# A change to a kernel

A Trainium2 kernel in raw Bass for eight cores. Each change is traced through the code before it is run; then its result is given, and at the end why.

## The inputs

From the reference program:

~~~python
D_MODEL = 2048
BATCH = 8
SEQ = 2048
DEPTH = 2
N_A_LAYERS = DEPTH // 2
N_B_LAYERS = DEPTH - N_A_LAYERS
NH_A = 8
DK_A = D_MODEL // 2 // NH_A
DV_A = D_MODEL // NH_A
QK_A = NH_A * DK_A
V_A = NH_A * DV_A
CONV_A = 4
CHUNK = 64
A_IN_COLS = 2 * QK_A + 3 * V_A + 2 * NH_A
NH_B = 16
DH_B = 128
W_B = NH_B * DH_B
QBLOCK = 128
ALPHA = (2.0 * DEPTH) ** 0.25
BETA = (8.0 * DEPTH) ** -0.25
LN_EPS = 1e-5
kernel_name = "yoco_mlstm_stickbreaking_hybrid"
def setup_inputs(seed: int = 0) -> dict:
    key = jax.random.key(seed)
    ks = jax.random.split(key, 16)
    f32 = jnp.float32
    nrm = lambda k, shape: jax.random.normal(k, shape, f32)
    x = nrm(ks[0], (BATCH, SEQ, D_MODEL))
    a_w_in = nrm(ks[1], (N_A_LAYERS, D_MODEL, A_IN_COLS)) * D_MODEL ** -0.5
    i_bias = 0.1 * nrm(ks[2], (N_A_LAYERS, NH_A))
    f_bias = jnp.linspace(3.0, 6.0, NH_A, dtype=f32)[None, :] + 0.1 * nrm(ks[3], (N_A_LAYERS, NH_A))
    a_gate_b = jnp.concatenate([i_bias, f_bias], axis=-1)
    a_conv_w = nrm(ks[4], (N_A_LAYERS, CONV_A, 2 * QK_A)) * CONV_A ** -0.5
    a_conv_b = 0.01 * nrm(ks[5], (N_A_LAYERS, 2 * QK_A))
    a_head_g = 1.0 + 0.02 * nrm(ks[6], (N_A_LAYERS, V_A))
    a_w_out = nrm(ks[7], (N_A_LAYERS, V_A, D_MODEL)) * (V_A ** -0.5) * BETA
    a_ln_g = 1.0 + 0.02 * nrm(ks[8], (N_A_LAYERS, D_MODEL))
    a_ln_b = 0.02 * nrm(ks[9], (N_A_LAYERS, D_MODEL))
    kv_w = nrm(ks[10], (D_MODEL, 2 * W_B)) * D_MODEL ** -0.5
    b_w_in = nrm(ks[11], (N_B_LAYERS, D_MODEL, 2 * W_B)) * D_MODEL ** -0.5
    b_w_out = nrm(ks[12], (N_B_LAYERS, W_B, D_MODEL)) * (W_B ** -0.5) * BETA
    b_ln_g = 1.0 + 0.02 * nrm(ks[13], (N_B_LAYERS, D_MODEL))
    b_ln_b = 0.02 * nrm(ks[14], (N_B_LAYERS, D_MODEL))
    return {"x": x, "a_w_in": a_w_in, "a_gate_b": a_gate_b, "a_conv_w": a_conv_w, "a_conv_b": a_conv_b,
            "a_head_g": a_head_g, "a_w_out": a_w_out, "a_ln_g": a_ln_g, "a_ln_b": a_ln_b,
            "kv_w": kv_w, "b_w_in": b_w_in, "b_w_out": b_w_out, "b_ln_g": b_ln_g, "b_ln_b": b_ln_b}
~~~

## The kernel

This version passes the check below. Parts that the changes do not touch are left out, as marked.

~~~python
import contextlib
import math
import numpy as np
import concourse.bass as bass
import concourse.mybir as mybir
from concourse.bass_utils import run_bass_kernel_spmd
F32 = mybir.dt.float32
BF16 = mybir.dt.bfloat16
AF = mybir.ActivationFunctionType
ALU = mybir.AluOpType
AX = mybir.AxisListType
S = 2048
D = 2048
KC = 16
NT = 16
NH_A = 8
NH_B = 16
NN = NH_A * NT
# ... lines 19 to 22 left out
K = 1024
SCALE = 128.0 ** -0.5
# ... lines 25 to 31 left out
class Plan:
# ... lines 33 to 46 left out
        self.busy, self.ring, self.slots = {}, 0, 19
        self.build()
    def e(self, *a):
        self.ev.append(a)
# ... lines 51 to 56 left out
    def qk_block(self, h, w, tb, first=False):
# ... lines 58 to 66 left out
        self.pend.append(j)
        if tb == 3 and 2 <= h < NH_A - 2:
            self.e("ldqk", h + 2, w)
        yield None
    def flush_silu(self):
        while self.pend:
            j = self.pend.pop(0)
            self.sil.append(j)
            self.e("silu", j)
    def abreast(self, gens):
        for _ in range(4):
            for g in gens:
                next(g)
    def g_tile(self, m, first=False):
        self.gbank.append(self.bank() if first else (1, 7)[m % 2])
        for c in range(0, KC, 4):
            self.e("g", m, c, c + 4)
            if c + 4 < KC:
                yield None
        self.slot[m] = x = min(y for y in range(self.slots) if y not in self.busy)
        self.busy[x] = m
        self.slotof.setdefault(x, []).append(m)
        self.e("gx", m)
        yield None
    def v_tile(self, m, first=False):
        self.vbank.append(self.bank() if first else 2)
        for c in range(0, KC, 8):
            self.e("v", m, c, c + 8)
            if c + 8 < KC:
                yield None
        self.e("vx", m)
        yield None
    def gv_stream(self):
# ... lines 100 to 106 stand in the diff
                    self.e("ldwoa", 2, -1)
    def free_slots(self, low):
        return max((self.slotof[x][-1] for x in self.slotof if x >= low), default=-1) if not any(x >= low for x in self.busy) else None
    def qk_stream(self):
        for h in range(2, NH_A):
            for tb in range(4):
                for w in range(2):
                    yield from self.qk_block(h, w, tb)
        self.e("ldwoa", 3, -1)
    def out_stream(self, X):
        o = self.out[X]
        for t in range(NT):
            self.ldx(X, t)
            self.e("needmid", X, t)
# ... lines 121 to 126 stand in the diff
            self.ldx(X, t + 1)
            for nb in range(4):
                q = 4 * t + nb
                self.ombank[X].append(o["banks"][q % len(o["banks"])])
                for c in range(0, KC, 4):
                    self.e("om", X, q, c, c + 4)
                    if c + 4 < KC:
                        yield None
                was, o["ev"] = o["ev"], q
                if was is not None:
                    self.e("ev", X, was)
                if not o["defer"] or nb == 3:
                    self.e("ev", X, q)
                    o["ev"] = None
                if nb in (1, 2) and o["fin"]:
                    self.finish(X, *o["fin"].pop(0))
                if nb == 2:
                    self.ldx(X, t + 2)
                if nb < 3:
                    yield None
            if X == "A" and self.xtp:
                self.e("xt", self.xtp.pop(0))
            self.e("norm", X, t)
            o["fin"] = [(t, 0), (t, 1)]
            if t == NT - 1:
                for f in o["fin"]:
                    self.finish(X, *f)
            yield None
    def finish(self, X, t, hf):
        i, q = t % 3, self.out[X]["q"]
        self.yst[X][t, hf] = (q, f"{X}y{i}{hf}{q}", self.nth(f"{X}y{i}{hf}{q}"))
        self.e("fin", X, t, hf)
        if X == "A" and hf == 1:
            self.xtp.append(t)
    def ldx(self, X, t):
        o = self.out[X]
        if t >= NT or t <= o["loaded"] or t > o["maxx"]:
# ... lines 164 to 169 left out
    def ld_mid(self, t):
        if t < NT and t > self.midl:
            self.midl = t
            self.e("ldmid", t)
# ... lines 174 to 190 left out
                order = [(0, 0), (0, 1), (0, 2), (1, 0), (1, 1), (1, 2), (0, 3), (1, 3)] + order[8:]
            for k, tb in order:
                j = len(self.pj)
                self.pj.append((h, "KQVZ"[k], tb))
                self.pjbank.append(self.pbank[j % len(self.pbank)])
                for c in range(0, KC, 4):
                    self.e("pj", j, c, c + 4)
                    if c + 4 < KC:
                        yield None
                if tb == 3:
                    self.ldwr(4 * h + k + 4)
                self.e("px", j)
                yield None
                if k == 3 and h == NH_B - 1 and tb < 2:
                    self.e("preload", tb)
                if k == 3 and tb == 3:
                    yield h
    def ldwr(self, u):
        if u < 64:
            self.e("ldwr", u)
    def bpull(self, n):
        for _ in range(n):
            if self.bdone >= NH_B - 1:
                return
            got = next(self.bstream, None)
            if got is not None:
                self.bdone = got
    def build(self):
        e = self.e
        self.out = {X: dict(banks=[1, 2, 3, 7] if X == "A" else [4, 5], ev=None, fin=[], defer=False, loaded=-1,
                            maxx=0 if X == "A" else NT, q="sp") for X in "AB"}
        self.xtp, self.midl = [], -1
        self.gst = {"done": -1, "loaded": 1, "used": -1}
# ... lines 224 to 231 stand in the diff
                e("gif", tb)
                self.flush_silu()
            else:
                e("gif", tb)
                if tb == 3:
                    e("gate1")
                for x, (h, w) in enumerate(heads):
                    for _ in self.qk_block(h, w, tb, True):
                        pass
                    if x:
                        was = self.pend.pop(0)
                        self.sil.append(was)
                        e("silu", was)
                    if tb == 3 and x < 3:
# ... lines 246 to 251 stand in the diff
                e("ldqk", 2, 0)
                e("ldqk", 2, 1)
                e("ldqk", 3, 0)
                e("ldqk", 3, 1)
            tiles = range(4 * tb, 4 * tb + 4)
            if tb == 0:
                self.abreast([self.g_tile(m, True) for m in tiles])
                gens = [self.v_tile(m, True) for m in tiles]
                for _ in range(2):
                    for g in gens:
                        next(g)
            else:
                for m in tiles:
                    for _ in self.g_tile(m, True):
                        pass
                    if m == 13:
                        e("gate5")
# ... lines 269 to 274 stand in the diff
        for i in range(2):
            e("ktr", i)
        e("sc", 0)
        e("kp", 0)
        given = 0
        for n in range(NN + 1):
            want = min(672, (516 * (n + 1)) // 100 if n < 100 else 516 + 6 * (n - 99)) - given
            given += want
            def fill(x):
                for _ in range(x):
                    next(gvs, None)
            if n + 1 < NN:
                e("sc", n + 1)
            if given < 672 or want:
                fill(want // 2)
            else:
                self.opfill("A", 1)
            if n + 1 < NN:
                e("kp", n + 1)
            if n < NN:
                e("st", n)
            if n >= 1:
                e("ob", n - 1)
            if given < 672 or want:
                fill(want - want // 2)
            else:
                self.opfill("A", 4 if n < NN else 3)
            if n >= 1:
                e("oc", n - 1)
            if n < NN:
                e("oa", n)
                del self.busy[self.slot[n]]
            self.flush_silu()
            if n >= 4:
                next(qks, None)
                next(qks, None)
            if n >= NN - 2 and n < NN:
# ... lines 312 to 320 stand in the diff
                    e("ldwoa", nb, self.free_slots(low))
                    self.slots = low
                    del woa[nb]
            if n == 120:
                self.ld_mid(0)
                self.ldx("A", 0)
            if n == 125:
                e("ldln", "A")
        assert not woa and given == 672
        self.bdone, self.bstream = -1, self.proj_stream()
        self.pbank = [4, 5, 1, 2, 3, 6]
        self.out["A"]["banks"] = [1, 2, 3, 7, 6, 4, 5]
        self.out["A"]["maxx"] = NT
        self.ldwr(0)
        self.ldwr(1)
        self.pull("A", 100000)
        self.ldwr(2)
        self.ldwr(3)
        self.bpull(24)
        e("xt", self.xtp.pop(0))
        self.bpull(8)
        self.pbank = [4, 5, 6]
        e("crossinit")
        while self.bdone < 0:
            self.bpull(1)
        last = False
        oB = self.out["B"]
        oB["defer"], oB["q"] = True, "pool"
        for k in range(NUN + 2):
            quota = 0
            if k < NUN:
                h = UNITS[k][0]
                while self.bdone < h:
# ... lines 354 to 370 left out
            elif last:
# ... lines 372 to 420 left out
        oB["defer"], oB["q"] = False, "sp"
# ... lines 422 to 428 left out
silu ACT has a q/k block in QT or KT
# ... lines 430 to 438 left out
gm POOL has an o/z tile's product times the head norm's scale
hg DVE has halved the scale of a head's norm
sc PE has a chunk's scores
stm DVE has a chunk's weighted scores
kp ACT has a chunk's weighted keys
num PE has a chunk's numerators
st PE has a chunk's state update
c32 DVE has the new state
cb ACT has the new state in bf16
oa DVE steps of a chunk's head norm, six each
rs POOL has a chunk's root
mk ACT has a chunk's mixed tile
pj PE has a cross projection block in its bank
pk ACT has moved a K, Q or V block
# ... lines 453 to 476 left out
        self.eng, self.sem, self.seen = eng, sem, {}
    def wait_ge(self, name, v):
        if v > self.seen.get(name, 0):
            self.seen[name] = v
            self.eng.wait_ge(self.sem(name), v)
def build():
# ... lines 483 to 489 left out
    a_g = dt_in("a_g", [NH_A, 128, KC, 512])
    a_v = dt_in("a_v", [NH_A, 128, KC, 256])
# ... lines 492 to 502 left out
    mid_a = nc.dram_tensor("mid_a", [NT, 128, D], BF16).ap()
    mid_b = nc.dram_tensor("mid_b", [4, 128, KC, 512], BF16).ap()
    plan = Plan()
    with contextlib.ExitStack() as es:
        M = es.enter_context(nc.sbuf_tensor("M", [128, 207 * 512], BF16))
# ... lines 508 to 510 left out
        def sem(name):
            if name not in sems:
                sems[name] = es.enter_context(nc.semaphore("s_" + name))
            return sems[name]
        for line in SEMS.split("\n"):
            if line:
                sem(line.split()[0])
        def mv(lo, cols, dt=BF16):
            nb = cols * (2 if dt == BF16 else 4)
            ap = M[:, lo // 2:(lo + nb) // 2]
            return ap if dt == BF16 else ap.bitcast(dt)
        class Bump:
            def __init__(self, lo, hi):
                self.p, self.hi = lo, hi
            def __call__(self, cols, dt=BF16):
                lo = self.p
                self.p += (cols * (2 if dt == BF16 else 4) + 31) // 32 * 32
                assert self.p <= self.hi, (self.p, self.hi)
                return mv(lo, cols, dt)
        def w16(lo, cols):
            return mv(lo, KC * cols).rearrange("p (c n) -> p c n", c=KC)
        al = Bump(205 * K + 640, 207 * K)
        IDB = al(128)
        MASKC = al(128, F32)
        STATS = [al(24, F32) for i in range(2)]
        MV = [al(2, F32) for i in range(2)]
        LS = [al(4, F32) for i in range(2)]
        NH = al(1, F32)
        XTv = mv(0, 4 * KC * 512).rearrange("p (b c j) -> p b c j", b=4, c=KC)
        WAG = [w16((64 + 24 * i) * K, 512) for i in range(2)]
        WAV = [w16((80 + 24 * i) * K, 256) for i in range(2)]
        WQK = [w16((112 + 4 * i) * K, 128) for i in range(4)]
        QT = mv(160 * K, 8 * 512).rearrange("p (b j) -> p b j", b=8)
        KT = mv(168 * K, 8 * 512).rearrange("p (b j) -> p b j", b=8)
        al = Bump(176 * K, 205 * K + 640)
        UB = [al(515, F32) for i in range(2)]
        ACC = [al(512, F32) for i in range(2)]
        VX = [al(VW) for i in range(4)] + [mv(160 * K - 1600 * (i + 1), VW) for i in range(15)]
# ... lines 549 to 556 stand in the diff
        STM = [al(128) for i in range(2)]
        KP = [al(128) for i in range(2)]
        WW = al(128, F32)
        FL = al(128, F32)
        DB = al(128, F32)
        PRT = al(80, F32)
        HALO = al(12, F32).rearrange("p (s k) -> p s k", s=4)
        Z3 = al(4, F32)
        BST = [al(6, F32) for i in range(2)]
        BMV = [al(2, F32) for i in range(2)]
        SS = [al(8, F32) for i in range(2)]
        al = Bump(128 * K, 160 * K - 15 * 1600)
        WGI = al(KC * 16).rearrange("p (c n) -> p c n", c=KC)
        ID32 = al(128, F32)
        ONE32 = al(128, F32)
        GB = al(16, F32)
        GI = al(128, F32)
        SPF = al(128, F32)
        BP = al(128, F32)
        AA = al(128, F32)
        TMP = al(128, F32)
        SMX = al(2, F32)
        ROW = al(512, F32)[0:1, :].rearrange("p (a b) -> p a b", a=4)
        SCN = al(3 * 136, F32)[0:1, :]
        SD0, SD1, SR2 = (SCN[:, 136 * i:136 * (i + 1)] for i in range(3))
# ... lines 582 to 588 stand in the diff
        VVs = [mv(144 * K + 4 * K * i, S).rearrange("p (t n) -> p t n", t=NT) for i in range(2)]
        VT = mv(152 * K, S)
        MS = [mv(156 * K + K * i, 512) for i in range(3)]
        SZ = [mv(80 * K + 2 * K * i, 512, F32) for i in range(NSZ)]
        al = Bump(176 * K, 205 * K + 640)
        U = [al(514, F32) for i in range(NU)]
        P = [al(514, F32) for i in range(NP)]
        A = [al(512) for i in range(6)] + [mv((106 + i) * K, 512) for i in range(4)]
        atl = [(al.p + 31) // 32 * 32, 160 * K, 164 * K]
        AT = [mv(lo, 2048).rearrange("p (j q) -> p j q", j=4) for lo in atl]
        al.p = atl[0] + 4 * K
        ZM = al(514)
        ZZ = al(2)
        WOBL = [64, 68, 72, 76, 90, 94, 98, 102, 120, 124, 144, 152, 112, 116, 168, 172]
        WOB = [mv(lo * K, 4 * 512).rearrange("p (c n) -> p c n", c=4) for lo in WOBL]
        MIDG = [w16(16 * i * K, 512) for i in range(2)]
        SCR = {"A": [[mv(lo, D // 2, F32) for lo in los] for los in
                     ((176 * K, 180 * K), (160 * K, 164 * K), (184 * K + 512, 188 * K + 512))],
               "B": [[mv(lo * K, D // 2, F32) for lo in los] for los in ((48, 52), (56, 60), (128, 136))]}
        LNG = {"A": mv(88 * K, D, F32), "B": mv(32 * K, D, F32)}
        LNB = {"A": mv(96 * K, D, F32), "B": mv(40 * K, D, F32)}
        XB = [mv((104 + 4 * i) * K, D) for i in range(2)]
        def sts(n):
            return n + 1 - (n + 1) // NT
        def kqv(j):
            return sum(kind != "Z" for _, kind, _ in plan.pj[:j + 1])
        def ms_before(z):
            return z // 3 - (z == 63)
        pjord = {p: j for j, p in enumerate(plan.pj)}
        kqvs = [kqv(j) for j in range(len(plan.pj))]
        zs_ = [j + 1 - kqvs[j] for j in range(len(plan.pj))]
        def before(m):
            x = plan.slotof[plan.slot[m]]
# ... lines 622 to 624 left out
        def blk(n):
            h, t = n // NT, n % NT
            return h, t, (4 * h + t // 4) % 8, slice((t % 4) * 128, (t % 4 + 1) * 128), t * 8 + h
        def tensor():
            pe, P_ = Engine(nc.tensor, sem), nc.tensor
            held = {}
            def take(bank, kind, x):
# ... lines 632 to 635 left out
                elif was == "ca":
                    pe.wait_ge("ca", y)
                elif was == "g":
                    pe.wait_ge("ge", y + 1)
                elif was == "v":
                    pe.wait_ge("ve", y + 1)
                elif was == "sc":
                    pe.wait_ge("stm", y + 1)
                elif was == "num":
                    pe.wait_ge("oa", 6 * y + 5)
                elif was == "st":
                    pe.wait_ge("c32", sts(y))
                elif was in ("omA", "omB"):
                    pe.wait_ge(was[2] + "ev", 2 * y + 1)
                elif was == "pj":
# ... lines 651 to 654 left out
                elif was == "fz":
                    pe.wait_ge("us", y + 1)
                elif was == "mix":
                    pe.wait_ge("mx", y + 1)
                elif was == "tp":
# ... lines 660 to 662 left out
            def qk(j, lo, hi):
# ... lines 664 to 666 left out
                if lo == 0:
# ... lines 668 to 670 left out
                for c in range(lo, hi):
# ... lines 672 to 704 left out
            def g(m, lo, hi):
                h, t = m // NT, m % NT
                bank = plan.gbank[m]
                if lo == 0:
# ... lines 709 to 711 left out
                for c in range(lo, hi):
# ... lines 713 to 718 left out
            def v(m, lo, hi):
                h, t = m // NT, m % NT
                bank = plan.vbank[m]
                if lo == 0:
                    take(bank, "v", m)
                    if h:
                        pe.wait_ge(f"d_wav{h % 2}", 16 * ((h + 1) // 2))
                for c in range(lo, hi):
                    if h == 0:
                        pe.wait_ge(f"d_v0{c // 8}", 16)
                    mm = P_.matmul(PS[bank][:, 0:256], lhsT=XTv[:, t // 4, c, (t % 4) * 128:(t % 4 + 1) * 128],
                                   rhs=WAV[h % 2][:, c, :], start=(c == 0), stop=(c == KC - 1))
                if hi == KC:
                    mm.then_inc(sem("vp"), 1)
            def sc(n):
                h, t, b, sl, col = blk(n)
                take(0, "sc", n)
                for w in range(2):
                    pe.wait_ge("silu", silord[plan.qkord[h, w, t // 4]] + 1)
                P_.matmul(PS[0][:, 0:128], lhsT=KT[:, b, sl], rhs=QT[:, b, sl], start=True, stop=True).then_inc(sem("sc"), 1)
            def st(n):
                h, t, b, sl, col = blk(n)
                nb = 4 + n % 2
                take(nb, "num", n)
                pe.wait_ge("stm", n + 1)
                pe.wait_ge("ve", n + 1)
                pe.wait_ge("iv", 2)
                mm = P_.matmul(PS[nb][:, 0:257], lhsT=STM[n % 2], rhs=VX[plan.slot[n]], start=True, stop=(t == 0))
                if t > 0:
                    pe.wait_ge("cb", sts(n - 1))
                    mm = P_.matmul(PS[nb][:, 0:257], lhsT=QT[:, b, sl], rhs=CB, start=False, stop=True)
                mm.then_inc(sem("num"), 1)
                if t < NT - 1:
                    take(6, "st", n)
                    pe.wait_ge("kp", n + 1)
                    P_.matmul(PS[6][:, 0:257], lhsT=KP[n % 2], rhs=VX[plan.slot[n]], start=True, stop=True).then_inc(sem("st"), 1)
            def om(X, q, lo, hi):
                t, nb = q // 4, q % 4
                bank = plan.ombank[X][q]
# ... lines 758 to 764 stand in the diff
                        pe.wait_ge("mx", 60 + t // 4 + 1)
                    else:
# ... lines 767 to 773 stand in the diff
                            pe.wait_ge("d_wob2", 32)
                        if nb == 3:
                            pe.wait_ge("d_wob3", 64)
                        lhsT = MIDG[t // 4 % 2][:, c, (t % 4) * 128:(t % 4 + 1) * 128]
                        rhs = WOB[4 * nb + c // 4][:, c % 4, :]
                    mm = P_.matmul(PS[bank][:, :], lhsT=lhsT, rhs=rhs, start=(c == 0), stop=(c == KC - 1))
                if hi == KC:
                    mm.then_inc(sem(X + "om"), 1)
            def pj(j, lo, hi):
                h, kind, tb = plan.pj[j]
                u = 4 * h + "KQVZ".index(kind)
                bank = plan.pjbank[j]
                if lo == 0:
                    take(bank, "pj", j)
                    pe.wait_ge(f"d_wr{u % 4}", 16 * (u // 4 + 1))
                    for p in range(2):
                        pe.wait_ge(f"d_x1t{p}", 16 * (2 * tb + 2))
                for c in range(lo, hi):
                    mm = P_.matmul(PS[bank][:, :], lhsT=WR[u % 4][:, c, :], rhs=XTv[:, tb, c, :],
                                   start=(c == 0), stop=(c == KC - 1))
                if hi == KC:
                    mm.then_inc(sem("pj"), 1)
            def fz(k, i):
                h, gq, sb = UNITS[k]
                n, w = 4 * k + i, width(k, i)
                take(n % 3, "fz", n)
                pe.wait_ge("pk", kqvs[pjord[h, "Q", gq]])
                pe.wait_ge("pk", kqvs[pjord[h, "K", sb]])
                t0 = gq * 512 + i * 128
                P_.matmul(PS[n % 3][:, 0:w], lhsT=QTs[h % 2][:, t0:t0 + 128],
                          rhs=KTs[h % 2][:, sb * 512:sb * 512 + w], start=True, stop=True).then_inc(sem("zf"), 1)
            tbuf = [PT, PS[6][:, :].bitcast(BF16)]
            def tp(k, pr):
# ... lines 807 to 834 left out
            own = dict(qk=qk, gif=gif, gate2=gate2, gate3=gate3, gate4=gate4, gate5=gate5, g=g, v=v, sc=sc,
                       st=st, om=om, pj=pj, fz=fz, tp=tp, av=av)
# ... lines 837 to 839 left out
        def scalar():
            ac, A_ = Engine(nc.scalar, sem), nc.scalar
            def qkx(j):
# ... lines 843 to 845 left out
                if tb == 0:
                    ac.wait_ge("iv", 5)
                    A_.copy(out=UB[u][:, 0:3], in_=Z3[:, 0:3]).then_inc(sem("u"), 1)
                else:
                    ac.wait_ge("u", ucum[plan.qkord[h, w, tb - 1] + 1])
                    A_.copy(out=UB[u][:, 0:3], in_=HALO[:, hl, :]).then_inc(sem("u"), 1)
                ac.wait_ge("qk", j + 1)
                A_.copy(out=UB[u][:, 3:515], in_=PS[bank][:, :]).then_inc(sem("u"), 1)
                if tb < 3:
                    ac.wait_ge("u", ucum[j] + 1)
                    A_.copy(out=HALO[:, hl, :], in_=PS[bank][:, 509:512]).then_inc(sem("u"), 1)
            def silu(j):
                h, w, tb = plan.qk[j]
                b = (4 * h + tb) % 8
                ac.wait_ge("acc", 4 * (j + 1))
                if h >= 2:
                    ac.wait_ge("num", NT * (h - 2) + 4 * tb + 4)
                A_.activation(out=(QT, KT)[w][:, b, :], in_=ACC[j % 2], func=AF.Silu).then_inc(sem("silu"), 1)
            def gate1():
                ac.wait_ge("cv", 1)
                A_.activation(out=TMP, in_=SPF, func=AF.Exp, scale=-1.0).then_inc(sem("ca"), 1)
                ac.wait_ge("ca", 1)
                A_.activation(out=SPF, in_=TMP, func=AF.Ln, bias=1.0, scale=1.0).then_inc(sem("ca"), 1)
            def gate5():
                ac.wait_ge("cv", 12)
                A_.activation(out=WW, in_=TMP, func=AF.Exp, bias=-0.5 * math.log(128.0), scale=1.0).then_inc(sem("ca"), 1)
                ac.wait_ge("cv", 13)
                A_.activation(out=FL, in_=BP, func=AF.Exp).then_inc(sem("ca"), 1)
                A_.activation(out=DB, in_=PS[7][:, 128:256], func=AF.Exp).then_inc(sem("ca"), 1)
            def gx(m):
                p, x = m % 2, plan.slot[m]
                ac.wait_ge("g", m + 1)
                ac.wait_ge("gt", m - 1)
                ac.wait_ge("oa", 6 * before(m) + 6)
                A_.activation(out=GT[x], in_=PS[plan.gbank[m]][:, 0:256], func=AF.Tanh, scale=0.5)
                A_.activation(out=GZ[p], in_=PS[plan.gbank[m]][:, 256:512], func=AF.Silu).then_inc(sem("ge"), 1)
            def vx(m):
                x, y = plan.slot[m], before(m)
                ac.wait_ge("vp", m + 1)
                if y >= 0 and y % NT < NT - 1:
                    ac.wait_ge("st", sts(y))
                elif y >= 0:
                    ac.wait_ge("num", y + 1)
                A_.copy(out=VX[x][:, 0:256], in_=PS[plan.vbank[m]][:, 0:256]).then_inc(sem("ve"), 1)
# ... lines 890 to 900 stand in the diff
                    ac.wait_ge("c32", sts(n))
                    ac.wait_ge("num", n + 1)
                    ac.wait_ge("ca", 5)
                    A_.activation(out=CB, in_=C32, func=AF.Copy, scale=DB[:, col + 8:col + 9]).then_inc(sem("cb"), 1)
# ... lines 905 to 912 stand in the diff
                for hf in range(2):
                    seg = SCR[X][t % 3][hf]
                    A_.activation(out=seg, in_=seg, func=AF.Identity, bias=LS[p][:, 3:4],
                                  scale=LS[p][:, 1:2]).then_inc(sem(X + "xn"), 1)
            def fin(X, t, hf):
                if X == "A":
                    ac.wait_ge("Afin", 2 * (2 * t + hf) + 2)
                    ac.wait_ge(f"d_x1t{t % 2}", 16 * (t // 2))
                    if t == 0:
                        ac.wait_ge("vp", NN)
                    A_.copy(out=XB[t % 2][:, hf * 1024:(hf + 1) * 1024], in_=SCR[X][t % 3][hf]).then_inc(sem("Axb"), 1)
            def px(j):
                h, kind, tb = plan.pj[j]
                bank = plan.pjbank[j]
                bsl = slice(tb * 512, (tb + 1) * 512)
                ac.wait_ge("pj", j + 1)
                if kind == "Z":
                    z = 4 * h + tb
                    ac.wait_ge("mx", z - NSZ + 1)
                    if z < NSZ:
                        ac.wait_ge("Aom", 64)
                    A_.activation(out=SZ[z % NSZ], in_=PS[bank][:, :], func=AF.Sigmoid).then_inc(sem("sg"), 1)
                elif kind == "V":
                    ac.wait_ge(f"d_vt{tb}", 16 * h)
                    ac.wait_ge("Aom", 64)
                    A_.copy(out=VT[:, bsl], in_=PS[bank][:, :]).then_inc(sem("pk"), 1)
                else:
                    ac.wait_ge("Aom", 64)
                    ac.wait_ge("zf", 40 * (h - 1))
                    A_.copy(out=(KTs if kind == "K" else QTs)[h % 2][:, bsl], in_=PS[bank][:, :]).then_inc(sem("pk"), 1)
            def fz(k, i):
                n, w = 4 * k + i, width(k, i)
                ac.wait_ge("zf", n + 1)
                ac.wait_ge("sn", n - NU + 1)
                A_.activation(out=U[n % NU][:, 512 - w:512], in_=PS[n % 3][:, 0:w], func=AF.Sigmoid,
                              scale=-SCALE).then_inc(sem("us"), 1)
            tbuf = [PT, PS[6][:, :].bitcast(BF16)]
            def tp(k, pr):
# ... lines 951 to 953 left out
                for jj in range(2):
                    j = 2 * pr + jj
                    f0 = j * 128 if sb == gq else 0
                    cp = A_.copy(out=AT[k % NAT][:, j, f0:512], in_=tbuf[pr][:, jj * 512 + f0:(jj + 1) * 512])
# ... lines 958 to 960 left out
            own = dict(qkx=qkx, silu=silu, gate1=gate1, gate5=gate5, gx=gx, vx=vx, kp=kp, st=st, ob=ob, norm=norm,
# ... lines 962 to 965 left out
        def vector():
# ... lines 967 to 977 left out
            def hgs(h):
# ... lines 979 to 994 left out
            def gate1():
# ... lines 996 to 998 left out
                V.tensor_tensor(out=SPF.rearrange("p (t h) -> p t h", h=8), in0=g3[:, :, 8:16],
                                in1=GB[:, 8:16].unsqueeze(1).broadcast_to([128, NT, 8]), op=ALU.add).then_inc(sem("cv"), 1)
                V.tensor_tensor(out=GI.rearrange("p (t h) -> p t h", h=8), in0=g3[:, :, 0:8],
                                in1=GB[:, 0:8].unsqueeze(1).broadcast_to([128, NT, 8]), op=ALU.add).then_inc(sem("cv"), 1)
# ... lines 1003 to 1036 left out
            def sc(n):
                h, t, b, sl, col = blk(n)
                ve.wait_ge("sc", n + 1)
                ve.wait_ge("ca", 3)
                ve.wait_ge("num", n - 1)
                V.scalar_tensor_tensor(out=STM[n % 2], in0=PS[0][:, 0:128], scalar=WW[:, col:col + 1],
                                       in1=MASKC, op0=ALU.mult, op1=ALU.mult).then_inc(sem("stm"), 1)
            def st(n):
                h, t, b, sl, col = blk(n)
                if t == NT - 1:
                    return
                ve.wait_ge("st", sts(n))
                ve.wait_ge("cb", sts(n) - 1)
                if t == 0:
                    V.tensor_copy(out=C32, in_=PS[6][:, 0:257]).then_inc(sem("c32"), 1)
                else:
                    ve.wait_ge("ca", 5)
                    ve.wait_ge("c32", sts(n) - 1)
                    V.scalar_tensor_tensor(out=C32, in0=C32, scalar=DB[:, col:col + 1], in1=PS[6][:, 0:257],
                                           op0=ALU.mult, op1=ALU.add).then_inc(sem("c32"), 1)
            def oa(n):
                h, t, b, sl, col = blk(n)
                p, nb = n % 2, 4 + n % 2
                ss = lambda i: SS[p][:, i:i + 1]
                ve.wait_ge("num", n + 1)
                V.bn_stats(out=BST[p], in_=PS[nb][:, 0:256]).then_inc(sem("oa"), 1)
                ve.wait_ge("cv", 14)
                V.tensor_scalar(out=ss(4), in0=PS[nb][:, 256:257], scalar1=-1.0, scalar2=FL[:, col:col + 1],
                                op0=ALU.mult, op1=ALU.max).then_inc(sem("oa"), 1)
                ve.wait_ge("oa", 6 * n + 2)
                V.tensor_scalar(out=ss(0), in0=PS[nb][:, 256:257], scalar1=ss(4), scalar2=RT_EPS,
                                op0=ALU.max, op1=ALU.mult).then_inc(sem("oa"), 1)
                V.bn_aggr(out=BMV[p], in_=BST[p]).then_inc(sem("oa"), 1)
                ve.wait_ge("oa", 6 * n + 4)
                ve.wait_ge("mk", n - 1)
                ve.wait_ge("gm", n + 1)
                V.scalar_tensor_tensor(out=HB[p], in0=PS[nb][:, 0:256], scalar=BMV[p][:, 0:1], in1=GT[plan.slot[n]],
                                       op0=ALU.subtract, op1=ALU.mult).then_inc(sem("oa"), 1)
                V.scalar_tensor_tensor(out=ss(1), in0=ss(0), scalar=ss(0), in1=BMV[p][:, 1:2],
                                       op0=ALU.mult, op1=ALU.add).then_inc(sem("oa"), 1)
            def ev(X, q):
                t, nb = q // 4, q % 4
                seg = SCR[X][t % 3][nb // 2][:, (nb % 2) * 512:(nb % 2 + 1) * 512]
                ve.wait_ge(X + "om", q + 1)
                _, slot, v = plan.xld[X][t, nb // 2]
# ... lines 1082 to 1085 left out
                V.bn_stats(out=STATS[t % 2][:, nb * 6:(nb + 1) * 6], in_=seg).then_inc(sem(X + "ev"), 1)
# ... lines 1087 to 1113 left out
            def crossinit():
                for q in range(NT):
# ... lines 1116 to 1125 left out
            rev = lambda ap, lo, hi: ap[:, lo:hi][:, ::-1]
# ... lines 1127 to 1167 left out
            own = dict(hgs=hgs, qkx=qkx, gate1=gate1, gate2=gate2, gate3=gate3, gate4=gate4, gate5=gate5, gx=gx, sc=sc, st=st,
                       oa=oa, ev=ev, norm=norm, fin=fin, px=px, crossinit=crossinit, sn=sn, sb=sb, mix=mix)
# ... lines 1170 to 1172 left out
        def load_x(q, X, t):
            for hf in range(2):
# ... lines 1175 to 1186 left out
                elif t == 0:
                    q.wait_ge("silu", 64)
                elif t <= 2:
                    q.wait_ge("num", NN)
                    q.wait_ge("oa", 6 * NN)
                    q.wait_ge("gt", NN)
                    q.wait_ge("st", sts(NN - 1))
# ... lines 1194 to 1201 left out
        def gpsimd():
# ... lines 1203 to 1215 left out
            def ldg(h):
                if h >= 2:
                    po.wait_ge("g", NT * (h - 1))
                G.dma_start(out=WAG[h % 2], in_=a_g[h]).then_inc(sem(f"d_wag{h % 2}"), 16)
                if h >= 2:
                    po.wait_ge("vp", NT * (h - 1))
                G.dma_start(out=WAV[h % 2], in_=a_v[h]).then_inc(sem(f"d_wav{h % 2}"), 16)
            WQ0 = mv(112 * K, 4 * KC * 128).rearrange("p (s n) -> p s n", s=4)
# ... lines 1224 to 1247 left out
            po.wait_ge("d_xt1", 80)
            ldg(1)
            def gx(m):
                h, x = m // NT, plan.slot[m]
# ... lines 1252 to 1254 left out
            def oa(n):
                p = n % 2
                po.wait_ge("iv", 3)
                po.wait_ge("oa", 6 * n + 6)
                G.tensor_tensor(out=SS[p][:, 2:3], in0=SS[p][:, 1:2], in1=NH, op=ALU.pow).then_inc(sem("rs"), 1)
            def ldwoa(nb, n):
                if nb == 0:
# ... lines 1262 to 1264 left out
                if nb < 2:
                    po.wait_ge("oa", 6 * n + 6)
                    po.wait_ge("num", n + 1)
                    po.wait_ge("st", sts(n))
                elif nb == 3:
                    po.wait_ge("qk", 64)
                elif nb == 2:
                    po.wait_ge("g", 112)
                G.dma_start(out=WOA[nb], in_=a_wo[nb]).then_inc(sem(f"d_woa{nb}"), 16)
# ... lines 1274 to 1277 left out
            def ldwr(u):
                if u < 4:
                    po.wait_ge("kp", NN)
                    po.wait_ge("num", NN)
                    if u >= 2:
                        po.wait_ge("Aom", 64)
# ... lines 1284 to 1286 left out
            def ldwob(i, after):
                nb, q = i // 4, i % 4
                if after >= 0:
                    po.wait_ge("sb", after + 1)
                po.wait_ge("Aom", 64)
                po.wait_ge("Aev", 128)
                if i in (10, 11):
                    po.wait_ge("av", 2 * LASTU)
                    po.wait_ge("pj", len(plan.pj))
                    for tb in range(4):
                        po.wait_ge(f"d_vt{tb}", 256)
                elif i >= 12:
                    po.wait_ge("pj", len(plan.pj))
                elif 4 <= i < 8:
                    for t in range(13, 16):
                        _, yslot, yv = plan.yst["A"][t, 1]
                        po.wait_ge("d_" + yslot, yv)
                    for p in range(2):
                        po.wait_ge(f"d_x1t{p}", 128)
                G.dma_start(out=WOB[i], in_=b_wo[nb][:, q * 4:(q + 1) * 4, :]).then_inc(sem(f"d_wob{0 if i < 10 else nb}"), 16)
            def ldx(X, t):
                if plan.xld[X][t, 0][0] == "pool":
                    load_x(po, X, t)
            def fin(X, t, hf):
                if plan.yst[X][t, hf][0] == "pool":
                    store_y(po, X, t, hf)
            own = dict(gx=gx, oa=oa, ldg=ldg, ldqk=ldqk, ldwoa=ldwoa, norm=norm, ldwr=ldwr, ldwob=ldwob, ldx=ldx, fin=fin)
            for name, *a in plan.ev:
                if name in own:
                    own[name](*a)
        def sync():
            sp, Q = Engine(nc.sync, sem), nc.sync
            Q.dma_start(out=PRT, in_=a_par).then_inc(sem("d_par"), 16)
            Q.dma_start(out=GB, in_=a_gate_b.partition_broadcast(128)).then_inc(sem("d_par"), 16)
# ... lines 1321 to 1343 stand in the diff
            def ldln(X):
                if X == "A":
                    sp.wait_ge("g", NN)
                else:
                    sp.wait_ge("pj", len(plan.pj))
                Q.dma_start(out=LNG[X], in_=(a_ln_g if X == "A" else b_ln_g).partition_broadcast(128)).then_inc(sem(f"d_{X}ln"), 16)
                Q.dma_start(out=LNB[X], in_=(a_ln_b if X == "A" else b_ln_b).partition_broadcast(128)).then_inc(sem(f"d_{X}ln"), 16)
            def fin(X, t, hf):
                if plan.yst[X][t, hf][0] == "sp":
                    store_y(sp, X, t, hf)
            def xt(t):
                sp.wait_ge("Axb", 2 * t + 2)
                sp.wait_ge("g", NN)
                sp.wait_ge("vp", NN)
                sp.wait_ge("qk", 64)
                Q.dma_start_transpose(out=XTv[:, t // 4, :, (t % 4) * 128:(t % 4 + 1) * 128], in_=XB[t % 2]).then_inc(sem(f"d_x1t{t % 2}"), 16)
            def px(j):
                h, kind, tb = plan.pj[j]
                if kind == "V":
                    sp.wait_ge("pk", kqvs[j])
                    if h >= 2:
                        sp.wait_ge("av", 20 * (h - 1))
                    Q.dma_start_transpose(out=VVs[h % 2][:, 4 * tb:4 * tb + 4, :], in_=VT[:, tb * 512:(tb + 1) * 512]).then_inc(sem(f"d_vt{tb}"), 16)
            def sb(k, i):
                n, w = 4 * k + i, width(k, i)
                if k >= LASTU:
                    return
                sp.wait_ge("sb", n + 1)
                sp.wait_ge("av", 2 * (k - NAT) + 2)
                Q.dma_start_transpose(out=AT[k % NAT][:, 0:w // 128, i * 128:(i + 1) * 128], in_=A[n % NA][:, 0:w]).then_inc(sem(f"d_tr{n % NA}"), 16)
            def mix(k):
                h, gq, sb_ = UNITS[k]
                z = 4 * h + gq
                if h == NH_B - 1 and gq < 2:
                    return
                sp.wait_ge("mx", z + 1)
                Q.dma_start(out=mid_b[gq][:, h, :], in_=MS[z % 3]).then_inc(sem(f"d_ms{z % 3}"), 16)
            def stored(g, hs):
                for h in hs:
                    z = 4 * h + g
                    sp.wait_ge(f"d_ms{z % 3}", 16 * (ms_before(z) + 1))
            def preload(g):
                sp.wait_ge("pj", len(plan.pj))
                stored(g, range(NH_B - 1))
                Q.dma_start(out=MIDG[g][:, 0:15, :], in_=mid_b[g][:, 0:15, :]).then_inc(sem(f"d_midg{g}"), 16)
            def midg(g):
                sp.wait_ge("Bom", 16 * (g - 1))
                stored(g, range(NH_B))
                Q.dma_start(out=MIDG[g % 2], in_=mid_b[g]).then_inc(sem(f"d_midg{g % 2}"), 16)
            own = dict(ldhg=ldhg, ktr=ktr, oc=oc, ldmid=ldmid, ldx=ldx, ldln=ldln, fin=fin, xt=xt, px=px, sb=sb, mix=mix, preload=preload, midg=midg)
# ... lines 1394 to 1396 left out
            for X in "AB":
                for t in range(NT):
                    for hf in range(2):
                        _, slot, v = plan.yst[X][t, hf]
                        sp.wait_ge("d_" + slot, v)
# ... lines 1402 to 1415 left out
def kernel(**inputs):
# ... lines 1417 to 1419 left out
    og = wi[:, 4096:6144].reshape(D, NH_A, 1, 256)
    zg = wi[:, 6144:8192].reshape(D, NH_A, 1, 256)
# ... lines 1422 to 1452 left out
~~~

## The check

Each version is built for the chip and then run in the instruction-level simulator with its race detector on. The run must end, and the outputs must be finite and agree with the reference within bounds. A version can fail by a data race, a semaphore race, a deadlock, NaN or inf, wrong values, a read of memory that it has not written, or a refusal by the build. The simulator fills memory that was never written with NaN and refuses most reads of bytes that still belong to an earlier tile.

## Change 1, to the kernel above

~~~diff
--- before.py
+++ after.py
@@ -100,7 +100,11 @@
         for m in range(NT, NN):
             yield from self.g_tile(m)
             yield from self.v_tile(m)
+            if m % NT == 5 and 3 <= m // NT + 1 < NH_A:
+                self.e("hgs", m // NT + 1)
             if m % NT == NT - 1:
+                if m // NT + 2 < NH_A:
+                    self.e("ldhg", m // NT + 2)
                 if m // NT + 2 < NH_A:
                     self.e("ldg", m // NT + 2)
                 if m // NT == 6:
@@ -121,6 +125,8 @@
             if X == "A":
                 self.ld_mid(t)
                 self.ld_mid(t + 1)
+                if t:
+                    self.ld_mid(t + 2)
             elif t % 4 == 0:
                 self.gst["used"] = t // 4 - 1
                 self.try_load()
@@ -224,8 +230,6 @@
         self.live = {X: self.out_stream(X) for X in "AB"}
         self.left = {"A": 15, "B": 0}
         heads = [(h, w) for h in range(2) for w in range(2)]
-        e("ldhg", 0)
-        e("ldhg", 1)
         for tb in range(4):
             if tb < 2:
                 self.abreast([self.qk_block(h, w, tb, True) for h, w in heads])
@@ -246,6 +250,9 @@
                         e(("gate2", "gate3", "gate4")[x])
                 self.flush_silu()
             if tb == 0:
+                e("ldhg", 0)
+                e("ldhg", 1)
+            if tb == 1:
                 e("hgs", 0)
                 e("hgs", 1)
             if tb == 3:
@@ -269,6 +276,8 @@
                     for _ in self.v_tile(m, True):
                         pass
         e("ldg", 2)
+        e("ldhg", 2)
+        e("hgs", 2)
         qks, gvs = self.qk_stream(), self.gv_stream()
         ktr = 0
         woa = {0: (14, 30), 1: (4, 92)}
@@ -312,9 +321,6 @@
                 self.opfill("A", 1)
             if n % 4 == 3 and (n + 5) // 4 < 32:
                 e("ktr", (n + 5) // 4)
-            if n % NT == NT - 1 and n // NT + 2 < NH_A:
-                e("ldhg", n // NT + 2)
-                e("hgs", n // NT + 2)
             for nb in list(woa):
                 low, start = woa[nb]
                 if n >= start and self.free_slots(low) is not None:
@@ -549,8 +555,8 @@
         GT = [al(256, F32) for i in range(4)] + [mv(160 * K - 1600 * (i + 1) + 544, 256, F32) for i in range(15)]
         GZ = [al(256, F32) for i in range(2)]
         HB = [al(256, F32) for i in range(2)]
-        MK = [al(256) for i in range(2)]
-        KN = [al(512).rearrange("p (t d) -> p t d", t=4) for i in range(3)]
+        MK = [al(256) for i in range(4)]
+        KN = [al(512).rearrange("p (t d) -> p t d", t=4) for i in range(2)]
         HGR = [al(256, F32) for i in range(2)]
         C32 = al(VW, F32)
         CB = al(VW)
@@ -582,7 +588,7 @@
         hv = lambda ap: ap.rearrange("p (h t) -> p h t", h=8)
         th = lambda ap: ap.rearrange("p (t h) -> p h t", h=8)
         WOA = [w16(lo * K, 512) for lo in (128, 144, 64, 112)]
-        MIDL = [w16((80 + 4 * i) * K, 128) for i in range(2)]
+        MIDL = [w16(lo * K, 128) for lo in (80, 84, 194)]
         WR = [w16(lo * K, 128) for lo in (168, 172, 112, 116)]
         QTs = [mv(128 * K + 4 * K * i, S) for i in range(2)]
         KTs = [mv(136 * K + 4 * K * i, S) for i in range(2)]
@@ -758,7 +764,7 @@
                 if lo == 0:
                     take(bank, "om" + X, q)
                     if X == "A":
-                        pe.wait_ge(f"d_midl{t % 2}", 16 * (t // 2 + 1))
+                        pe.wait_ge(f"d_midl{t % 3}", 16 * (t // 3 + 1))
                         pe.wait_ge(f"d_woa{nb}", 16)
                     elif t < 8:
                         pe.wait_ge(f"d_midg{t // 4}", 16)
@@ -767,7 +773,7 @@
                         pe.wait_ge(f"d_midg{t // 4 % 2}", 32)
                 for c in range(lo, hi):
                     if X == "A":
-                        lhsT, rhs = MIDL[t % 2][:, c, :], WOA[nb][:, c, :]
+                        lhsT, rhs = MIDL[t % 3][:, c, :], WOA[nb][:, c, :]
                     else:
                         pe.wait_ge("d_wob0", 160)
                         if nb == 2 and c >= 8:
@@ -890,11 +896,11 @@
             def kp(n):
                 h, t, b, sl, col = blk(n)
                 i = n // 4
-                ac.wait_ge(f"d_kn{i % 3}", 16 * (i // 3 + 1))
+                ac.wait_ge(f"d_kn{i % 2}", 16 * (i // 2 + 1))
                 ac.wait_ge("ca", 3)
                 if n >= 2:
                     ac.wait_ge("st", sts(n - 2))
-                A_.activation(out=KP[n % 2], in_=KN[i % 3][:, n % 4, :], func=AF.Copy, scale=WW[:, col:col + 1]).then_inc(sem("kp"), 1)
+                A_.activation(out=KP[n % 2], in_=KN[i % 2][:, n % 4, :], func=AF.Copy, scale=WW[:, col:col + 1]).then_inc(sem("kp"), 1)
             def st(n):
                 h, t, b, sl, col = blk(n)
                 if t < NT - 1:
@@ -905,8 +911,8 @@
             def ob(n):
                 p = n % 2
                 ac.wait_ge("rs", n + 1)
-                ac.wait_ge(f"d_mk{p}", 16 * (n // 2))
-                A_.activation(out=MK[p], in_=HB[p], func=AF.Copy, scale=SS[p][:, 2:3]).then_inc(sem("mk"), 1)
+                ac.wait_ge(f"d_mk{n % 4}", 16 * (n // 4))
+                A_.activation(out=MK[n % 4], in_=HB[p], func=AF.Copy, scale=SS[p][:, 2:3]).then_inc(sem("mk"), 1)
             def norm(X, t):
                 p = t % 2
                 ac.wait_ge(X + "nm", 3 * t + 3)
@@ -1321,23 +1327,31 @@
             def ldhg(h):
                 if h >= 2:
                     sp.wait_ge("gm", NT * (h - 1))
+                else:
+                    sp.wait_ge("d_xt1", 32)
                 Q.dma_start(out=HGR[h % 2], in_=a_hg[:, h * 256:(h + 1) * 256].partition_broadcast(128)).then_inc(sem(f"d_hg{h % 2}"), 16)
             def ktr(i):
                 h, tb = i // 4, i % 4
                 sp.wait_ge("silu", silord[plan.qkord[h, 1, tb]] + 1)
-                sp.wait_ge("kp", 4 * (i - 3) + 4)
-                Q.dma_start_transpose(out=KN[i % 3], in_=KT[:, i % 8, :]).then_inc(sem(f"d_kn{i % 3}"), 16)
+                sp.wait_ge("kp", 4 * (i - 2) + 4)
+                Q.dma_start_transpose(out=KN[i % 2], in_=KT[:, i % 8, :]).then_inc(sem(f"d_kn{i % 2}"), 16)
             def oc(n):
-                h, t, p = n // NT, n % NT, n % 2
+                h, t, p = n // NT, n % NT, n % 4
                 sp.wait_ge("mk", n + 1)
                 Q.dma_start(out=mid_a[t][:, h * 256:(h + 1) * 256], in_=MK[p]).then_inc(sem(f"d_mk{p}"), 16)
             def ldmid(t):
                 sp.wait_ge("vp", 112)
-                if t >= 2:
-                    sp.wait_ge("Aom", 4 * (t - 1))
+                if t == 2:
+                    sp.wait_ge("num", NN)
+                    sp.wait_ge("oa", 6 * NN)
+                    sp.wait_ge("st", sts(NN - 1))
+                    for p in range(4):
+                        sp.wait_ge(f"d_mk{p}", 4 * NN)
+                elif t >= 3:
+                    sp.wait_ge("Aom", 4 * (t - 2))
                 n = NT * (NH_A - 1) + t
-                sp.wait_ge(f"d_mk{n % 2}", 16 * (n // 2 + 1))
-                Q.dma_start_transpose(out=MIDL[t % 2], in_=mid_a[t]).then_inc(sem(f"d_midl{t % 2}"), 16)
+                sp.wait_ge(f"d_mk{n % 4}", 16 * (n // 4 + 1))
+                Q.dma_start_transpose(out=MIDL[t % 3], in_=mid_a[t]).then_inc(sem(f"d_midl{t % 3}"), 16)
             def ldx(X, t):
                 if plan.xld[X][t, 0][0] == "sp":
                     load_x(sp, X, t)
~~~

### Trace

1. Hunks in order.
- `gv_stream`: `hgs` for heads 3 to 7 at m%16==5, `ldhg` at m%16==15.
- `out_stream`: a third `ld_mid(t + 2)` once t ≥ 1.
- `build`: the first two `ldhg` move to tb 0 and their `hgs` to tb 1. `ldhg 2` and `hgs 2` follow `ldg 2`. The pair in the chunk loop goes.
- SBUF: `MK` 2→4, `KN` 3→2, `MIDL` gains a slot at 194K.
- `om`: `d_midl` and `MIDL` modulo 3.
- `kp`, `ktr`: modulo 2. `ob`, `oc`: modulo 4.
- `ldhg`: h<2 waits `d_xt1` ≥ 32.
- `ldmid`: new waits for t==2, `Aom` 4(t-2) for t ≥ 3.

2. Space. `MK` plus `KN` was 2·512+3·1024 = 4096 bytes and is now 4·512+2·1024 = 4096. The layout after them does not move, so the Bump assert is unaffected.

3. What lies under `MIDL[2]`? It is 16·128·2 = 4096 bytes, 194K to 198K, which is offset 18432 to 22528 from 176K. `UB` takes 2·2080 = 4160, `ACC` ends at 8256. `VX` on-chip slots at 544 each (the stride to `GT` in the other slots; `VW` itself is left out) end at 10432, `GT` at 14528, `GZ` at 16576, `HB` at 18624, `MK` at 20672, `KN` at 22720. So the slot covers the tail of `HB[1]`, all of `MK`, `KN[0]` and most of `KN[1]`. `SCR["A"]` ends at 192K+512 and is clear of it.

4. Are those users finished when `ldmid(2)` writes? It waits `num` 128, `oa` 768, `st` sts(127) = 128-8 = 120, and each `d_mk{p}` ≥ 4·128 = 512. Each p gets 32 stores of 16, which is 512, so all reads of `MK` have landed. Each store waited for `mk`, so every `ob` has read `HB`. `oa` 768 covers the writes of `HB`.
`KN` is subtler. `st` stops at n=126, since t==15 makes no state, and `kp(127)` reads `KN[1][:, 3, :]`, offset 22464 to 22720, which overlaps by 64 bytes. The closer is ACT order: `kp(127)` is issued in iteration 126, `ob(127)` in iteration 128, and `mk` 128 lies behind `d_mk3` 512. The Trainium skill gives ScalarE a strict FIFO, and `gx` already lets one `ge` increment cover two activations. That read is done before the load.

5. Could `ldmid(2)` be queued on SP ahead of `oc(127)`, which would hang? It is emitted at t==1 of stream A. A tile takes 16 yields: three chunk yields in each of four blocks, three block ends, one at the tile's end. `self.left` for A is 15, so if the left-out `opfill` honours it, the fills before the loop's end stop at block 3's third chunk, still t=0. `pull("A", 100000)` comes after the loop, when `oc(127)` has been emitted. The t=0 pass asks only for 0 and 1, guarded by `if t:`. No hang from this order.

6. `ldmid` reuse. At t=1 both 2 and 3 are emitted. `ldmid(3)` overwrites slot 0 and waits `Aom` 4, tile 0's four blocks, already emitted. At t=2, `ldmid(4)` waits 8. The last, 15, waits 52, tile 12 done, the previous owner of slot 0. `om` waits `d_midl0` ≥ 16·6 = 96 for t=15, and slot 0 is loaded at 0, 3, 6, 9, 12, 15. Each load on a semaphore starts after `om` consumed the previous one, so no wait mixes two loads.
The source `mid_a[t]` is written by n = 16h+t, all with n%4 == t%4. For t=0, `d_mk0` ≥ 16·29 = 464 covers n=0,16,...,112.

7. Who writes 194K to 198K afterwards? In the cross phase `A` reuses it. `crossinit` on DVE is partly left out, but it follows `ev(A, 63)`, which waits `Aom` 64 on the same queue. ACT's `fz` waits `zf`, which lies behind `pk` and so behind `Aom` 64. The last read, `om` of t=14, precedes these.

8. `KN` with two slots. `ktr(i)` waits `kp` ≥ 4(i-2)+4: i=2 needs 4, i=3 needs 8, i=31 needs 120. `ktr(2)` is emitted at n=3, after `kp(4)`; `kp(8)` at n=7 needs `d_kn0` ≥ 32, already queued. `ktr(31)` is emitted at n=119 and used by `kp(124)` at n=123. No cycle, and loads per semaphore are serial.

9. `MK` with four slots. `ob(n)` waits `d_mk{n%4}` ≥ 16·(n//4), so the store of n-4 is done: n=4 waits 16, n=127 waits 496. `oc` uses the same index and semaphore. `HB` stays at two slots under `mk` n-1. This closes.

10. Head-scale loads. `ldhg(h)` for h ≥ 2 waits `gm` 16(h-1). `ldhg(2)` needs 16, with tiles 0 to 15 already emitted. At m=31, `ldhg(3)` needs 32, and `gx(31)` is emitted. `hgs(3)` is at m=37, before tile 48; the last pair is `ldhg(7)` at m=95 and `hgs(7)` at m=101, before 112. Order 0 to 7 holds, with no head doubled or missing. The wait on `gm` protects HGR's old contents, which Pool's product reads, from the load.

11. Does emitting `hgs(0)` at tb 1 hang tiles 0 to 3, whose Pool `gx` needs the scale? Pool stalls there, so DVE must reach tb 1 without Pool. ACT's `gx(2)` waits `gt` ≥ 1; the line naming `gt`'s engine is left out, but `gm` is Pool's and `gx` is also in DVE's table, which fits `gt` being DVE's. The tb-1 qk blocks use PE, ACT and DVE, and banks come back through `ge` and `ve`, both ACT. Pool has only `gx` events before that point, its prologue loads being issued earlier. No cycle shows.

12. Can the new `d_xt1` ≥ 32 be reached, and is it sound? Pool already waits 80 on it, so at least five DMAs raise it. The issuing lines are left out. If several are in flight, 32 could be met by mixed increments; the Trainium skill warns of that for waits that guard data. Here the wait only delays a load into fresh `HGR`, and no data from those DMAs is used by it. Some risk of a semaphore complaint remains without a printed line to show it.

13. Weighing. The riskiest new access is the 194K transpose over `HB`, `MK` and `KN`; it closes on `sp.wait_ge(f"d_mk{p}", 4 * NN)` with ACT's order for `kp(127)`, and on the 15-pull limit for SP's order. The residual doubts are the intermediate `d_xt1` count and the unseen `gt` line. The forecast is that the version passes.

Verdict before the run: it passes the check (chance of passing: 77 in 100).

### Result

The version passed the check. It also gave the right result on a Trainium2 chip.

## Why change 1 passed

A near version failed with a data race:

~~~text
RaceCondition: Single-core race (core 0)
WRITE(M) without proper synchronization with prior op READ(M) that updates s_d_mk0 to 512, but this WRITE only waited on s_d_mk0 >= 496. Both are SDMA packets (numbered per (queue, engine) ring, over the whole run, in the order their producers registered them): prior is packets on HWDGE queue of SP (qSPDynamicHW) engines 0,1,2,3,4,5,6,7,8,9,10,11,12,13,14,15 (#169 on engine 0); current is packets on HWDGE queue of SP (qSPDynamicHW) engines 0,1,2,3,4,5,6,7,8,9,10,11,12,13,14,15 (#173 on engine 0): the two DMAs spray these bytes over their engines differently (or the simulator does not know whic [cut]
[cut]
~~~

From that version to this one:

~~~diff
--- before.py
+++ after.py
@@ -126,5 +126,6 @@
                 self.ld_mid(t)
                 self.ld_mid(t + 1)
-                self.ld_mid(t + 2)
+                if t:
+                    self.ld_mid(t + 2)
             elif t % 4 == 0:
                 self.gst["used"] = t // 4 - 1
@@ -1345,5 +1346,6 @@
                     sp.wait_ge("oa", 6 * NN)
                     sp.wait_ge("st", sts(NN - 1))
-                    sp.wait_ge("mk", NN)
+                    for p in range(4):
+                        sp.wait_ge(f"d_mk{p}", 4 * NN)
                 elif t >= 3:
                     sp.wait_ge("Aom", 4 * (t - 2))
~~~

The fragile spot is the third `MIDL` slot at 194K, laid over bytes the chunk loop still uses: the tail of `HB[1]`, all four `MK` buffers, `KN[0]` and most of `KN[1]`. The transpose `ldmid(2)` writes there, while `oc` stores on the same SP queue may still be reading `MK`.

In the passing version `ldmid(2)` waits for every `d_mk{p}` to reach `4 * NN` = 512, which is 32 stores of 16 each. `oa` covers the writes of `HB`, and `st` covers the reads of `KN` up to `kp(126)`. The 512 waits also cover the reads of `HB` by `ob` and the read of `KN[1]` by `kp(127)`, since each store waited for `mk` and `kp(127)` precedes `ob(127)` on ScalarE.

The near version waited for `mk` ≥ 128 instead. That says ScalarE has written `MK`, not that the store has read it. `ob(124)` waits only for `d_mk0` ≥ 16·31 = 496, the figure in the message. The store that raises it to 512 is `oc(124)`, likely the named READ, and `ldmid(2)` is likely the WRITE; both are SDMA packets on SP's queue.

`if t:` belongs to the repair. Stream A likely starts at n=126 (`opfill` is left out). A load queued at t=0 would precede `oc(125)` to `oc(127)`, so with the 512 waits SP would block on its own later stores (not run).

The deciding rule is a skill page's: nothing orders two DMAs across the DMA engines, even when both are on one queue; the full completion count does.

The trace in hindsight. The forecast was right. Step 4 decided it, with step 5 showing that the 512 waits can be met: 16 yields per tile against 15 pulls keeps `ldmid(2)` behind `oc(127)`. Recounted: 32 stores of 16 give 512, `sts(127)` is 120, and `KN[1]`'s last part overlaps by 64 bytes.



Steps 5 (`opfill`), 7 (`crossinit`), 11 (`gt`) and 12 (`d_xt1`) rested partly on left-out lines. The passing run settles, for the checker, the doubts of steps 11 and 12: no hang, and no semaphore race on `d_xt1`. The separate chip run gave the right result.

To carry over. When a new DMA destination is laid over buffers that earlier DMAs may read through other rings, check that it waits for those DMAs' full completion counts, not for the compute that filled the buffers, and that every DMA of the same queue that it waits for is queued ahead of it.
